# A change to a kernel

A Trainium2 kernel in raw Bass. Each change is traced through the code before it is run; then its result is given, and at the end why.

## The inputs

From the reference program:

~~~python
D_MODEL = 1024
BATCH = 1
SEQ = 1024
DEPTH = 1
DEC_BATCH = 8
DEC_SEQ = 4
PAST_LEN = 8192
PAGE_SIZE = 128
DN_HEADS = 4
DN_DK = 128
DN_DV = 128
DN_CONV = 4
DN_CHUNK = 64
GLA_HEADS = 4
GLA_DK = 64
GLA_DV = 128
GLA_GATE_RANK = 16
GLA_TAU = 16.0
GLA_CHUNK = 64
CONF_DIM = 512
CONF_WIDTH = 31
N_EXPERTS = 64
TOP_K = 8
N_GROUPS = 8
TOPK_GROUPS = 4
EXPERT_FF = 256
SHARED_FF = 256
ROUTE_SCALE = 2.5
MOE_BLOCK = 128
N_BRANCH = 3
BRANCH_DIM = 512
EPS = 1e-6
DN_QK = DN_HEADS * DN_DK
DN_V = DN_HEADS * DN_DV
DN_CONV_CH = 2 * DN_QK + DN_V
GLA_QK = GLA_HEADS * GLA_DK
GLA_V = GLA_HEADS * GLA_DV
IN_SIZES = (DN_CONV_CH, DN_V, DN_HEADS, DN_HEADS, GLA_QK, GLA_QK, GLA_V, GLA_V, GLA_GATE_RANK, 2 * CONF_DIM, N_BRANCH * D_MODEL)
IN_TOTAL = DN_CONV_CH + DN_V + 2 * DN_HEADS + 2 * GLA_QK + 2 * GLA_V + GLA_GATE_RANK + 2 * CONF_DIM + N_BRANCH * D_MODEL
kernel_name = "hybrid_deltanet_gla_conformer_moe_step"
F32 = jnp.float32
~~~

The reference program's inputs, by name, type and shape:

~~~text
x_prompt: float32 [1, 1024, 1024]
x_sample: float32 [8, 4, 1024]
state_delta: float32 [1, 8, 4, 128, 128]
state_delta_conv: float32 [1, 8, 3, 1536]
state_gla: float32 [1, 8, 4, 64, 128]
state_conv: float32 [1, 8, 30, 512]
c_prompt: float32 [1, 1024]
c_sample: float32 [8, 1024]
ada_w: float32 [1, 1024, 6144]
ada_b: float32 [1, 6144]
norm_mix_w: float32 [1, 1024]
w_in: float32 [1, 1024, 7704]
dn_conv_w: float32 [1, 4, 1536]
dn_A_log: float32 [1, 4]
dn_dt_bias: float32 [1, 4]
dn_norm_w: float32 [1, 128]
gla_gate_w: float32 [1, 16, 256]
gla_gate_b: float32 [1, 256]
gla_norm_w: float32 [1, 128]
conf_dw_w: float32 [1, 31, 512]
conf_dw_b: float32 [1, 512]
conf_ln_w: float32 [1, 512]
conf_ln_b: float32 [1, 512]
w_branch: float32 [1, 3, 512, 1024]
w_out: float32 [1, 1024, 1024]
norm_ffn_w: float32 [1, 1024]
router_w: float32 [1, 1024, 64]
router_bias: float32 [1, 64]
exp_w_gate: float32 [1, 64, 1024, 256]
exp_w_up: float32 [1, 64, 1024, 256]
exp_w_down: float32 [1, 64, 256, 1024]
sh_w_gate: float32 [1, 1024, 256]
sh_w_up: float32 [1, 1024, 256]
sh_w_down: float32 [1, 256, 1024]
final_norm_w: float32 [1024]
~~~

## The kernel

This version passes the check below. Parts that the changes do not touch are left out, as marked.

~~~python
from contextlib import ExitStack
import concourse.bass as bass
from concourse import mybir
F32 = mybir.dt.float32
ACT = mybir.ActivationFunctionType
ALU = mybir.AluOpType
AX = mybir.AxisListType
P = 128
D = 1024
KT = D // P
SEQ = 1024
SB, SL = 8, 4
# ... lines 13 to 15 left out
CW = T // NCH
# ... lines 17 to 50 left out
class Steps:
# ... lines 52 to 56 left out
    def end(self, count):
        assert self.n == self.per, (self.n, self.per)
        self.n, self.base = self.first + self.per * count, 0
# ... lines 60 to 78 left out
class Core:
    def __init__(self, nc, ctx, a):
        self.nc, self.ctx, self.a = nc, ctx, a
        self.sems = []
        sb = lambda name, *shape: ctx.enter_context(nc.sbuf_tensor(name, [P, *shape], F32))
        self.xT = sb("xT", KT, T)
        self.x_keep = nc.dram_tensor("x_keep", (P, KT * T), F32, kind="Internal").ap()
        self.big = sb("big", 12 * T + WORK + KT * T)
        self.oT = self.big[:, 0:12 * T].rearrange("p (a b) -> p a b", b=T)
        self.work = self.big[:, 12 * T:12 * T + WORK]
        self.hT = self.big[:, 12 * T + WORK:].rearrange("p (a b) -> p a b", b=T)
        self.ident = sb("ident", P)
        self.ones = sb("ones", P)
        self.pair = sb("pair", LEVELS + 1, C)
        self.causal = sb("causal", C)
        self.causal_s = sb("causal_s", NS)
        self.inseq = sb("inseq", SB)
        self.carry = sb("carry", T)
        self.pick = sb("pick", 3 * H, P)
        self.pick8 = sb("pick8", 8, P)
        self.unit8 = sb("unit8", 8, 8)
        self.prm = sb("prm", P)
        self.mod = sb("mod", 6 * KT, NSEQ)
        self.ps = ctx.enter_context(nc.psum_tensor("ps", [P, 8, 512], F32))
    def sem(self, name):
        self.sems.append(self.nc.alloc_semaphore(name))
        return self.sems[-1]
    def fresh_semaphores(self):
        self.nc.all_engine_barrier()
        self.nc.clear_and_free_semaphores(self.sems)
        self.nc.all_engine_barrier()
# ... lines 110 to 115 stand in the diff
    xin = w.take(9, D)
    junk = k.hT[:, 0:2, 0:D]
    prm_in = w.take(P)
    cin, csl = w.take(D), w.take(D)
    rstd, eps = w.take(NC + 1), w.take(1)
    slots = [k.ada_slots[0], k.ada_slots[1]] + [k.oT[:, 4:12, :].rearrange("p a b -> p (a b)")[:, 4096 + x * AG:4096 + (x + 1) * AG] for x in range(2)]
    x_loaded = [k.sem(f"x_loaded{t}") for t in range(NC + 1)]
    prm_loaded, c_loaded = k.sem("prm_loaded"), k.sem("c_loaded")
    ada_loaded, ada_used = [k.sem(f"ada_loaded{s}") for s in range(4)], k.sem("ada_used")
    consts_done, pool_step = k.sem("consts_done"), k.sem("setup_pool_step")
    silu_done, c_zeroed, eps_ready = k.sem("silu_c_done"), k.sem("c_zeroed"), k.sem("eps_ready")
    x_turned, x_copied, x_copied_v = k.sem("x_turned"), k.sem("x_copied"), k.sem("x_copied_by_vector")
    c_turned, c_copied, p_turned, p_copied = k.sem("c_turned"), k.sem("c_copied"), k.sem("p_turned"), k.sem("p_copied")
    squared, rooted, inverted, rstd_spread, normed = (k.sem("mix_" + x) for x in ("squared", "rooted", "inverted", "rstd_spread", "normed"))
    mod_copied, mod_turned, mod_ready = k.sem("mod_copied"), k.sem("mod_turned"), k.sem("mod_ready")
    ident_done, dstep = k.sem("ident_done"), k.sem("setup_dve_step")
    PARTS = ((0, 4 * P, 7, 0), (4 * P, SEQ, 1, 0), (SEQ, T, 0, P))
    with nc.Block() as block:
        @block.sync
        def _(sp):
            sp.dma_start(cin[0:1, :], a["c_prompt"]).then_inc(c_loaded, 16)
            sp.dma_start(cin[1:NSEQ, :], a["c_sample"]).then_inc(c_loaded, 16)
            for t in range(NC):
                sp.dma_start(xin[:, t, :], a["x_prompt"][0, t * P:(t + 1) * P, :]).then_inc(x_loaded[t], 16)
                if t == 1:
                    for name, n in (("ada_b", 48), ("norm_mix_w", 8), ("norm_ffn_w", 8), ("conf_dw_b", 4), ("conf_ln_w", 4),
                                    ("conf_ln_b", 4), ("dn_norm_w", 1), ("gla_norm_w", 1), ("gla_gate_b", 2)):
                        src = a[name][0].rearrange("(n p) -> n p", p=P)
                        sp.dma_start(prm_in[PRM[name]:PRM[name] + n, :], src).then_inc(prm_loaded, 16)
# ... lines 145 to 158 left out
        def _(g):
            st = Steps(g, pool_step)
            g.memset(eps[:, :], EPS).then_inc(eps_ready, 1)
            st(g.memset(k.ident[:, :], 0.0))
            g.affine_select(out=k.ident[:, :], in_=k.ident[:, :], compare_op=ALU.not_equal, fill=1.0,
                            base=0, pattern=[[-1, P]], channel_multiplier=1).then_inc(ident_done, 1)
            g.memset(k.pair[:, :, :], 0.0)
# ... lines 166 to 174 left out
            for l in range(LEVELS):
                s = 1 << l
                v = k.pair[:, l, :].rearrange("p (b h r) -> p b h r", h=2, r=s)
# ... lines 178 to 181 left out
            for l in range(LEVELS):
                s = 1 << l
                v = k.pair[:, l, :].rearrange("p (b h r) -> p b h r", h=2, r=s)[:, :, 1, :]
# ... lines 185 to 191 left out
            st(g.tensor_copy(k.pair[:, LEVELS, :], k.ident[:, :]))
            for l in range(LEVELS):
                s = 1 << l
                v = k.pair[:, l, :].rearrange("p (b h r) -> p b h r", h=2, r=s)[:, :, 1, :]
# ... lines 196 to 201 left out
            for j in range(8):
                ins = g.tensor_copy(k.pick8[:, j, :], bcast(k.ident[:, j:j + 1], P))
            ins.then_inc(consts_done, 1)
# ... lines 205 to 228 left out
        def _(pe):
            pe.wait_ge(ident_done, 1)
            pe.wait_ge(silu_done, 1)
            for j in range(KT):
                ins = pe.transpose(ps[:, 1, j * 32:(j + 1) * 32], csl[0:32, j * P:(j + 1) * P], k.ident[0:32, 0:32])
            ins.then_inc(c_turned, 1)
            for t in range(NC + 1):
                n = tokens_of(t)
                pe.wait_ge(x_loaded[t], 16)
                if t >= 2:
                    pe.wait_ge(x_copied, t - 1)
                    pe.wait_ge(x_copied_v, t - 1)
                for j in range(KT):
                    ins = pe.transpose(ps[:, 2 + 2 * (t % 2) + j // 4, (j % 4) * P:(j % 4) * P + n], xin[0:n, t, j * P:(j + 1) * P],
                                       k.ident[0:n, 0:n])
                ins.then_inc(x_turned, 1)
                if t == 3:
                    pe.wait_ge(prm_loaded, 160)
                    pe.transpose(ps[:, 0, 0:N_PRM], prm_in[0:N_PRM, :], k.ident[0:N_PRM, 0:N_PRM]).then_inc(p_turned, 1)
            pe.wait_ge(c_copied, 1)
            for x in range(3):
                pe.wait_ge(ada_loaded[x], 16)
                ada_product(k, pe, 6, slots[x], x).then_inc(ada_used, 1)
            pe.wait_ge(inverted, 1)
            for lo, hi, bank, at in PARTS:
                for t in range(lo // P, -(-hi // P)):
                    n = tokens_of(t)
                    ins = pe.matmul(ps[:, bank, at + t * P - lo:at + t * P - lo + n], bcast(rstd[0:n, t:t + 1], P), k.ident[0:n, 0:n],
                                    start=True, stop=True)
                ins.then_inc(rstd_spread, 1)
            for x in range(3, KT):
                pe.wait_ge(ada_loaded[x % 4], 16 * (x // 4 + 1))
                ada_product(k, pe, 6, slots[x % 4], x).then_inc(ada_used, 1)
# ... lines 262 to 267 stand in the diff
            st(v.memset(rstd[:, :], 1.0))
            v.memset(csl[0:32, :], 0.0).then_inc(c_zeroed, 1)
            v.wait_ge(c_turned, 1)
            v.tensor_copy(k.cT[:, :, :].rearrange("p a b -> p (a b)"), ps[:, 1, 0:KT * 32]).then_inc(c_copied, 1)
            for t in range(NC + 1):
                n = tokens_of(t)
                v.wait_ge(x_turned, t + 1)
                v.tensor_copy(k.xT[:, 0:4, t * P:t * P + n], ps[:, 2 + 2 * (t % 2), :].rearrange("p (k n) -> p k n", k=4)[:, :, 0:n])\
                 .then_inc(x_copied_v, 1)
                if t == 3:
                    v.wait_ge(p_turned, 1)
                    v.tensor_copy(k.prm[:, 0:N_PRM], ps[:, 0, 0:N_PRM]).then_inc(p_copied, 1)
            v.wait_ge(rooted, 1)
            v.reciprocal(rstd[:, :], rstd[:, :]).then_inc(inverted, 1)
            v.wait_ge(x_copied, NC + 1)
            v.wait_ge(x_copied_v, NC + 1)
            for p, (lo, hi, bank, at) in enumerate(PARTS):
                v.wait_ge(rstd_spread, p + 1)
                for half in range(2):
                    js = slice(4 * half, 4 * half + 4)
                    ins = v.tensor_tensor(k.hT[:, js, lo:hi], k.xT[:, js, lo:hi],
                                          bcast(ps[:, bank, at:at + hi - lo].unsqueeze(1), 4, hi - lo), ALU.mult)
                ins.then_inc(normed, 1)
            v.wait_ge(mod_turned, 1)
            v.wait_ge(p_copied, 1)
            add_mod(k, v, 0, 2, st).then_inc(mod_ready, 1)
            v.wait_ge(mod_ready, 1)
            v.wait_ge(normed, 3)
            for j in range(5):
                v.tensor_scalar(k.hT[:, j, 0:SEQ], k.hT[:, j, 0:SEQ], k.mod[:, KT + j, 0:1], k.mod[:, j, 0:1], ALU.mult, ALU.add)
# ... lines 298 to 303 left out
def ada_product(k, pe, bank, slot, x):
    for j in range(4):
        ins = pe.matmul(k.ps[32 * j:32 * j + 32, bank, :], k.cT[:, x, :], slot[:, j * 512:(j + 1) * 512],
                        start=(x == 0), stop=(x == KT - 1))
    return ins
def turn_mod(k, pe, bank):
    for u in range(4):
        ins = pe.transpose(k.ps[:, bank, u * P:(u + 1) * P], k.mod_rows[:, u * P:(u + 1) * P], k.ident[:, :])
    return ins
def add_mod(k, v, g, bank, st):
    m = k.mod[:, 16 * g:16 * g + 16, :]
    ins = v.tensor_tensor(m.rearrange("p (j u) s -> p j u s", u=4),
                          k.ps[:, bank, :].rearrange("p (u j s) -> p j u s", u=4, j=4)[:, :, :, 0:NSEQ],
                          bcast(k.prm[:, 16 * g:16 * g + 16].rearrange("p (j u) -> p j u", u=4).unsqueeze(3), 4, 4, NSEQ), ALU.add)
    if g == 1:
        return ins
    st(ins)
    scale = k.mod[:, (1 if g == 0 else 4) * KT:(2 if g == 0 else 5) * KT, :]
    c0 = PRM["norm_mix_w" if g == 0 else "norm_ffn_w"]
    return v.scalar_tensor_tensor(scale, scale, 1.0, bcast(k.prm[:, c0:c0 + KT].unsqueeze(2), KT, NSEQ), ALU.add, ALU.mult)
def delta_project(k):
    nc, a, ps = k.nc, k.a, k.ps
# ... lines 326 to 340 left out
    before = spare.take(DNC, SB, DNK)
# ... lines 342 to 350 left out
    ada_used, mod_copied, mod_turned, mod_added = (k.sem("dn_" + x) for x in ("ada_used", "mod_copied", "mod_turned", "mod_added"))
# ... lines 352 to 379 left out
    with nc.Block() as block:
# ... lines 381 to 401 left out
        def _(pe):
            pe.wait_ge(st_loaded, 32)
            for t in range(DNC):
                pe.transpose(ps[:, 6, t * SB * DNK:(t + 1) * SB * DNK], prev_in[0:SB * DNK, t * P:(t + 1) * P],
                             k.ident[0:SB * DNK, 0:SB * DNK])
            pe.transpose(ps[:, 7, 0:4 * DNC], taps_in, k.ident[64:64 + 4 * DNC, 64:64 + 4 * DNC]).then_inc(st_turned, 1)
# ... lines 408 to 413 left out
            def turn_small():
                pe.wait_ge(st_copied, 2)
                pe.wait_ge(small_copied, 1)
                for t in range(NT9):
                    n = P if t < NC else NS
                    pe.transpose(ps[0:n, 6, t * 2 * H:(t + 1) * 2 * H], k.low[0:2 * H, t * C:t * C + n], k.ident[0:2 * H, 0:2 * H])
# ... lines 420 to 444 left out
                            ada_product(k, pe, 7, k.ada_slots[x % 2], x % KT).then_inc(ada_used, 1)
            for b in range(NBK):
                block_of(b)
            pe.wait_ge(g_ready, 1)
            pe.wait_ge(mod_added, 1)
            flat = k.gcol[:, :, :].rearrange("p t h -> p (t h)")
            pe.matmul(ps[:, 6, 256:256 + NC * H], k.causal[:, :], flat[:, 0:NC * H], start=True, stop=True)
            pe.matmul(ps[0:NS, 6, 256 + NC * H:256 + NT9 * H], k.causal_s[0:NS, :], flat[0:NS, NC * H:NT9 * H], start=True, stop=True)
            pe.matmul(ps[:, 6, 320:320 + NC * H], k.ones[:, :], flat[:, 0:NC * H], start=True, stop=True)
            pe.matmul(ps[0:NS, 6, 320 + NC * H:320 + NT9 * H], same[0:NS, :],
                      flat[0:NS, NC * H:NT9 * H], start=True, stop=True).then_inc(g_summed, 1)
            for b in range(NBK, NBQ):
                block_of(b)
                for x in range(4 * (b - NBK), 4 * (b - NBK) + 4):
                    pe.wait_ge(squared, x + 1)
                    for c in range(NCH):
                        ins = pe.matmul(ps[32 * c:32 * c + 8, 7, 0:CW], k.unit8[:, x, :], sq[:, x % 4, c * CW:(c + 1) * CW],
                                        start=(x == 0), stop=(x == 2 * H - 1))
                    ins.then_inc(sq_summed, 1)
            pe.wait_ge(conv_done[0], NBQ + 1)
            pe.wait_ge(conv_done[1], NBQ + 1)
            pe.wait_ge(emptied[0], NBQ + 1)
            pe.wait_ge(emptied[1], NBQ + 1)
            for t in range(DNC):
                pe.transpose(ps[0:DNK, t // 4, (t % 4) * P:(t % 4 + 1) * P], tails[:, t, 0:DNK], k.ident[:, :])
                ins = pe.transpose(ps[0:SB * DNK, 3 + t // 4, (t % 4) * P:(t % 4 + 1) * P], tails[:, t, DNK:DNK * NSEQ],
                                   k.ident[:, :])
            ins.then_inc(tails_turned, 1)
            pe.wait_ge(sums_copied, 1)
            for t in range(NT9):
# ... lines 475 to 480 stand in the diff
        @block.scalar
        def _(act):
            st = Steps(act, astep)
            act.sem_inc(silu_done, 2)
            act.activation(cin[:, 0, 0:DNK], k.ones[:, 0:DNK], ACT.Copy, scale=0.0).then_inc(emptied[0], 1)
            act.wait_ge(small_done, 1)
            act.wait_ge(low_zeroed, 1)
            for c in range(NCH):
                ins = act.activation(k.low[0:24, c * CW:(c + 1) * CW], ps[32 * c:32 * c + 24, 3, 0:CW], ACT.Copy)
            ins.then_inc(small_copied, 1)
            act.activation(cin[:, 1, 0:DNK], k.ones[:, 0:DNK], ACT.Copy, scale=0.0).then_inc(emptied[1], 1)
            act.wait_ge(st_copied, 2)
            act.wait_ge(gate_in, 1)
            st(act.activation(ea[:, :, :], ea[:, :, :], ACT.Exp, scale=-1.0))
            act.activation(head[:, 2 * H:3 * H], head[:, H:2 * H], ACT.Exp)
            act.activation(beta[:, :, :], ba[:, :, 0:H], ACT.Sigmoid).then_inc(gate_exp, 1)
            act.activation(ea[:, :, :], ea[:, :, :], ACT.Ln, bias=1.0).then_inc(gate_ln, 1)
            def evacuate(i):
                for u in range(2):
                    act.wait_ge(filled[u], i + 1)
                    act.wait_ge(conv_done[u], i + 1)
                    act.activation(chunks(cin[:, u, DNK:DNK + T]), ps[:, 3 * u:3 * u + 3, 0:CW], ACT.Copy)
                    act.activation(cs[:, u, :, 0:DNK], before[:, i * 2 + u, :, :], ACT.Copy)
                    act.activation(cs[:, u, :, DNK:], ps[:, 3 * u + 2, CW - NS:CW].rearrange("p (s l) -> p s l", l=SL),
                                   ACT.Copy).then_inc(emptied[u], 1)
            def silu(i):
                for u in range(2):
                    act.wait_ge(conv_done[u], i + 2)
                    act.activation(k.qkv[:, i * 2 + u, :], acc[:, u, :], ACT.Silu)\
                       .then_inc(silu_done, 1)
# ... lines 511 to 539 left out
        def _(v):
# ... lines 541 to 565 left out
                        x, y = cin[:, u, tap:tap + SEQ], acc[:, u, 0:SEQ]
                        xs, ys = cs[:, u, :, tap:tap + SL], samples(acc[:, u, :])
                        if tap == 0:
                            v.tensor_copy(tails[:, i * 2 + u, 0:DNK], cin[:, u, SEQ:SEQ + DNK])
                            v.tensor_copy(tails[:, i * 2 + u, DNK:].rearrange("p (s r) -> p s r", r=DNK), cs[:, u, :, SL:])
                            v.tensor_scalar(y, x, f, None, ALU.mult)
                            st(v.tensor_scalar(ys, xs, f, None, ALU.mult))
                            continue
                        v.scalar_tensor_tensor(y, x, f, y, ALU.mult, ALU.add)
                        ins = v.scalar_tensor_tensor(ys, xs, f, ys, ALU.mult, ALU.add)
                        if tap < DNK:
                            st(ins)
                    ins.then_inc(conv_done[u], 1)
            for i in range(NBK):
                conv(i)
                if i == 1:
                    v.wait_ge(mod_turned, 1)
                    add_mod(k, v, 1, 6, st).then_inc(mod_added, 1)
            v.wait_ge(g_summed, 1)
            st(v.memset(k.Gcol[:, NC, :], 0.0))
            v.tensor_copy(k.Gcol[:, 0:NC, :], ps[:, 6, 256:256 + NC * H].rearrange("p (t h) -> p t h", h=H))
            v.tensor_copy(k.Gcol[0:NS, NC, :], ps[0:NS, 6, 256 + NC * H:256 + NT9 * H])
            st(v.memset(k.eLast[:, NC, :], 0.0))
            v.tensor_copy(k.eLast[:, 0:NC, :], ps[:, 6, 320:320 + NC * H].rearrange("p (t h) -> p t h", h=H))
            st(v.tensor_copy(k.eLast[0:NS, NC, :], ps[0:NS, 6, 320 + NC * H:320 + NT9 * H]))
            v.tensor_tensor(k.kdec[:, :, :], k.eLast[:, :, :], k.Gcol[:, :, :], ALU.subtract).then_inc(G_copied, 1)
            for b in range(NBK, NBQ):
                conv(b)
            v.wait_ge(sq_summed, 2 * H)
            for c in range(NCH):
# ... lines 596 to 602 stand in the diff
            sums = ps[:, 7, CW:CW + NT9 * 2 * H].rearrange("p (t x) -> p t x", x=2 * H)
            for x, dst in ((0, k.sum_q), (H, k.coef)):
                v.tensor_scalar(dst[:, 0:NC, :], sums[:, 0:NC, x:x + H], EPS, None, ALU.add)
                ins = v.tensor_scalar(dst[0:NS, NC, :], sums[0:NS, NC, x:x + H], EPS, None, ALU.add)
            ins.then_inc(sums_ready, 1)
            v.wait_ge(roots_done, 1)
            st(v.reciprocal(k.coef[:, :, :], k.coef[:, :, :]))
            v.wait_ge(gate_exp, 1)
            st(v.tensor_tensor(k.coef[:, :, :], k.coef[:, :, :], beta[:, :, :], ALU.mult))
            v.wait_ge(G_exp, 1)
            v.tensor_tensor(k.kdec[:, :, :], k.kdec[:, :, :], k.coef[:, :, :], ALU.mult)
            v.wait_ge(tails_turned, 1)
            v.wait_ge(silu_done, 2 * NBQ + 2)
            v.tensor_copy(tails_rows[32:32 + SB * DNK, :].rearrange("p (b n) -> p b n", n=512), ps[0:SB * DNK, 3:6, :])\
             .then_inc(tails_copied, 1)
OUTS = [("y_prompt", (1, SEQ, D)), ("y_sample", (SB, SL, D)),
        ("prompt_state_delta", (1, 1, H, P, P)), ("prompt_state_delta_conv", (1, 1, DNK, DNC * P)),
        ("prompt_state_gla", (1, 1, H, GDK, P)), ("prompt_state_conv", (1, 1, CFK, CFC * P)),
        ("sample_state_delta", (1, SB, H, P, P)), ("sample_state_delta_conv", (1, SB, DNK, DNC * P)),
        ("sample_state_gla", (1, SB, H, GDK, P)), ("sample_state_conv", (1, SB, CFK, CFC * P))]
SW = 36 * SB
FILL = dict(rows=1, products=1, turned1=2, turned0=4, first=2, level=1, levelxy=1, levelx=1, solved=2, new=2, end=2)
PER_CHUNK = 32
GLA_TILES = 12
def delta_rule(k):
    nc, a, ps = k.nc, k.a, k.ps
    w = Area(k.work[:, k.work_after_qkv:])
    k.gla = k.xT
    lo, hi = Area(k.oT[:, 0:4, :].rearrange("p a b -> p (a b)")), Area(k.oT[:, 8:12, :].rearrange("p a b -> p (a b)"))
    ring = k.fill_ring = w.take(3, KT, P)
# ... lines 633 to 638 left out
    x, qe, eGr, S = hi.take(H, C), hi.take(H, C), hi.take(H, C), hi.take(H, C)
# ... lines 640 to 642 left out
    F0 = 6
# ... lines 644 to 659 left out
    fill_filled, fill_drained = k.sem("dr_fill_filled"), k.sem("dr_fill_drained")
# ... lines 661 to 696 left out
    with nc.Block() as block:
# ... lines 698 to 723 left out
        def _(pe):
            fed = [0]
            def fill(to):
                while fed[0] < to:
                    u, j = divmod(fed[0], KT)
                    f, c = divmod(u, NCH)
                    if j == 0:
                        if c == 0:
                            pe.wait_ge(fill_loaded[f % 3], 16 * (f // 3 + 1))
                        if u >= 2:
                            pe.wait_ge(fill_drained, u - 1)
                    ins = pe.matmul(ps[:, F0 + u % 2, 0:CW], ring[:, f % 3, j, :], k.hT[:, j, c * CW:(c + 1) * CW],
# ... lines 736 to 738 left out
                    fed[0] += 1
            for i in range(NC + 1):
# ... lines 741 to 754 left out
                for p in (1, 0):
# ... lines 756 to 760 left out
                    for hh in range(2):
                        h = 2 * p + hh
                        pe.transpose(ps[0:n, 4 + p, 2 * hh * P:(2 * hh + 1) * P], k.qkv[:, H + h, cols], k.ident[:, :])
                        ins = pe.transpose(ps[0:n, 4 + p, (2 * hh + 1) * P:(2 * hh + 2) * P], k.qkv[:, 2 * H + h, cols], k.ident[:, :])
# ... lines 765 to 767 left out
                for p in range(2):
                    pe.wait_ge(prod_done, H * i + 2 * p + 2)
                    for h in (2 * p, 2 * p + 1):
                        ins = pe.transpose(ps[0:n, h, 0:n], lv[0][0:n, h, 0:n], k.ident[0:n, 0:n])
                    ins.then_inc(first_filled, 1)
                fill(filled_by[i, "first"])
                for l in range(1, levels):
# ... lines 775 to 792 left out
                    if l < levels - 1:
                        for p in range(2):
                            pe.wait_ge(level_done, level_at(i, l, p))
                            for hh in range(2):
                                h = 2 * p + hh
                                ins = pe.transpose(ps[0:n, 4 + p, hh * n:(hh + 1) * n], XY[0:n, h, 1, 0:n], k.ident[0:n, 0:n])
# ... lines 799 to 830 left out
            quad = [slice(NS * h, NS * h + NS) for h in range(H)]
            pe.wait_ge(w_done, 2 * NC + 2)
            for h in range(H):
                pe.matmul(ps[quad[h], 0, 0:P], XY[0:NS, h, 1, 0:NS], vs[0:NS, h, :], start=True, stop=False)
            for b in range(SB):
                for h in range(H):
                    ins = pe.matmul(ps[quad[h], 0, 0:P], nwx[:, h, b * NS:(b + 1) * NS], S0[h][:, b, :], start=False, stop=(b == SB - 1))
            ins.then_inc(xs_filled, 1)
            for h in range(H):
                ins = pe.matmul(ps[quad[h], 4, 256:256 + P], k.qkv[:, H + h, SEQ:T], k.ident[:, :], start=True, stop=True)
            ins.then_inc(kq_filled, 1)
            fill(filled_by[NC, "new"])
            pe.wait_ge(xs_done, 1)
            fill(filled_by[NC, "end"])
            pe.wait_ge(qe_done, NC + 1)
            for h in range(H):
                pe.matmul(ps[quad[h], 1, 0:P], am[0:NS, h, 0, 0:NS], x[0:NS, h, :], start=True, stop=False)
            for b in range(SB):
                for h in range(H):
                    ins = pe.matmul(ps[quad[h], 1, 0:P], qex[:, h, b * NS:(b + 1) * NS], S0[h][:, b, :], start=False, stop=(b == SB - 1))
            ins.then_inc(os_filled, 1)
            pe.wait_ge(vexp_ready, 1)
            pe.wait_ge(kdq_done, 1)
            for half in range(2):
                for h in range(H):
                    if half:
                        pe.wait_ge(ss_done, h + 1)
                    pe.matmul(ps[:, SS_BANK[h], :], kdq[quad[h], :], vexp[quad[h], half * 512:(half + 1) * 512],
                              start=True, stop=True).then_inc(ss_filled, 1)
# ... lines 860 to 865 stand in the diff
            def drain(by):
                while (drained[0] + 1) * KT <= by:
                    u = drained[0]
                    f, c = divmod(u, NCH)
                    cs = slice(c * CW, (c + 1) * CW)
                    act.wait_ge(fill_filled, u + 1)
                    dst = k.gla[:, f, cs] if f < 8 else k.oT[:, 4 + f - 8, cs]
                    act.activation(dst, ps[:, F0 + u % 2, 0:CW], ACT.Copy, scale=GDK ** -0.5 if f < 2 else 1.0).then_inc(fill_drained, 1)
                    drained[0] += 1
            for i in range(NC + 1):
                n, levels, cols = tokens(i)
                def key_value(p):
                    act.wait_ge(turned_filled, 2 * i + (1 if p else 2))
                    for hh in range(2):
                        h = 2 * p + hh
                        kk, vv = ps[0:n, 4 + p, 2 * hh * P:(2 * hh + 1) * P], ps[0:n, 4 + p, (2 * hh + 1) * P:(2 * hh + 2) * P]
                        act.activation(ke[0:n, h, :], kk, ACT.Copy, scale=k.eG[0:n, i, h:h + 1])
                        if i < NC:
                            act.activation(kd[0:n, h, :], kk, ACT.Copy, scale=k.kdec[0:n, i, h:h + 1])
                        ins = act.activation(vs[0:n, h, :], vv, ACT.Copy, scale=k.inv_k[0:n, i, h:h + 1])
                    ins.then_inc(kv_done, 1)
                act.wait_ge(arg_done, i + 1)
                act.activation(dec[0:n, :, 0:n], dec[0:n, :, 0:n], ACT.Exp).then_inc(dec_done, 1)
                act.activation(eGr[:, :, 0:n], ps[:, 4, 0:H * n].rearrange("p (h n) -> p h n", h=H), ACT.Exp).then_inc(eg_done, 1)
                drain(filled_by[i, "products"])
                key_value(1)
                drain(filled_by[i, "turned1"])
                key_value(0)
                drain(filled_by[i, "first"])
                for l in range(1, levels):
# ... lines 896 to 939 left out
        def _(g):
# ... lines 941 to 943 left out
            for i in range(NC + 1):
                n, levels, _ = tokens(i)
                g.wait_ge(prod_done, H * (i + 1))
                for l in range(levels):
# ... lines 948 to 952 left out
                    g.tensor_tensor(lv[l % 2][0:n, :, 0:n], am[0:n, :, 1, 0:n], bcast(k.pair[0:n, l, 0:n].unsqueeze(1), H, n), ALU.mult)\
                     .then_inc(level_ready, 1)
        @block.vector
        def _(v):
# ... lines 957 to 960 left out
            for i in range(NC + 1):
                n, levels, cols = tokens(i)
                eye = k.ident[0:n, 0:n]
# ... lines 964 to 1028 left out
def gla_rule(k):
    nc, a, ps = k.nc, k.a, k.ps
# ... lines 1031 to 1045 left out
    S = [carry_w.take(2, P) for _ in range(2)]
# ... lines 1047 to 1053 left out
    B4, B5, F0 = 4, 5, 6
# ... lines 1055 to 1107 left out
    with nc.Block() as block:
# ... lines 1109 to 1133 left out
        def _(pe):
            done = [0]
            def fill(to):
                while done[0] < to:
# ... lines 1138 to 1140 left out
                    bank = F0 + u % 2
# ... lines 1142 to 1149 left out
                    if kind == "gates":
                        pe.wait_ge(k.gw_loaded, 16)
                        ins = pe.matmul(ps[:, bank, 0:CW], gw[:, y, :], k.low[:, cs], start=True, stop=True)
                    elif kind == "q":
                        tt = 4 * y + x
                        n = P if tt < NC else NS
                        ins = pe.transpose(ps[0:H, bank, x * P:x * P + n], k.sum_q[0:n, tt, :], k.ident[0:n, 0:n])
                    elif kind == "sum":
                        pe.wait_ge(squared, x + 1)
                        ins = pe.matmul(ps[0:8, bank, 0:CW], k.unit8[:, x, :], sq[:, x, cs], start=(x == 0), stop=(x == H - 1))
                    elif kind == "spread":
                        ins = pe.matmul(ps[:, bank, 0:CW], k.pick8[:, y, :], fac[:, cs], start=True, stop=True)
                    else:
                        ins = pe.matmul(ps[:, bank, 0:CW], ring[:, tile_of[kind, y] % 3, x, :], k.hT[:, x, cs],
# ... lines 1164 to 1168 left out
            for i in range(NC + 1):
                n, levels, _, cols = tokens(i)
                u = i % 2
                for p in range(2):
# ... lines 1173 to 1189 left out
                    pe.transpose(ps[0:n, B4, 0:P], Kf[p][:, LEVELS, 0:n], k.ident[:, :])
                    for hh in range(2):
                        ins = pe.transpose(ps[0:n, B4, (1 + hh) * P:(2 + hh) * P], k.gla[:, 4 + 2 * p + hh, cols], k.ident[:, :])
# ... lines 1193 to 1201 left out
                            pe.matmul(outs[:, 2 * p:2 * p + 2, b, :], S0[p][:, b, :], pair_q[:, p, b], start=(p == 0 and b == 0), stop=False)
                    for h in range(H):
                        p, hh = divmod(h, 2)
                        pe.wait_ge(at_ready, 4 * i + h + 1)
                        ins = pe.matmul(ps[:, B4, h * NS:(h + 1) * NS], kdv[p][0:NS, 1 + hh, :], AT[h][0:NS, 0:NS],
                                        start=False, stop=(h == H - 1))
                    ins.then_inc(O_filled, 1)
                    pe.wait_ge(S_drained, i + 1)
                    for m in range(SB):
                        p, half = divmod(m, 4)
                        pe.wait_ge(kexp_ready, p + 1)
                        if m == 1:
                            pe.wait_ge(O_drained, i + 2)
                        if m >= 2:
                            pe.wait_ge(s0_renewed, m - 1)
                        for b in range(2):
                            ins = pe.matmul(ps[:, (B5, B4)[m % 2], b * 256:(b + 1) * 256], kexp[p][:, 2 * half + b, :],
                                            kdv[p][:, 1:3, :].rearrange("p a b -> p (a b)"), start=True, stop=True)
                        ins.then_inc(s0_filled, 1)
                        fill(points[i, m])
                    continue
                pe.wait_ge(S_drained, i + 1)
                for h in range(H):
                    p, hh = divmod(h, 2)
                    pe.wait_ge(at_ready, 4 * i + h + 1)
                    pe.matmul(ps[:, B4, h * C:(h + 1) * C], S[p][:, hh, :], E[u][p][:, LEVELS, :], start=True, stop=False)
                    ins = pe.matmul(ps[:, B4, h * C:(h + 1) * C], kdv[p][:, 1 + hh, :], AT[h][:, :], start=False, stop=True)
                ins.then_inc(O_filled, 1)
                for p in range(2):
                    ins = pe.matmul(ps[:, B5, p * 256:(p + 1) * 256], kdv[p][:, 0, :],
# ... lines 1232 to 1237 stand in the diff
            def drain(to):
                while done[0] < len(units) and ends[done[0]] <= to:
                    u = done[0]
                    kind, y, c = units[u]
                    cs = slice(c * CW, (c + 1) * CW)
                    done[0] += 1
                    if not on_act[u]:
                        continue
                    act.wait_ge(filled, u + 1)
                    src_ps = ps[:, F0 + u % 2, 0:CW]
                    if kind == "gates":
                        if y and c == 0:
                            act.wait_ge(bcum_done, 1)
                        act.activation(lg[:, cs], src_ps, ACT.Identity, bias=k.column("gla_gate_b", y)).then_inc(by_act, 1)
                        if c == NCH - 1:
                            act.wait_ge(lg_abs, y + 1)
                            act.activation(ab[:, :], ab[:, :], ACT.Exp, scale=-1.0).then_inc(astep, 1)
                            act.wait_ge(astep, y + 1)
                            act.activation(ab[:, :], ab[:, :], ACT.Ln, bias=1.0).then_inc(lg_ln, 1)
                    elif kind == "z":
                        act.activation(z[:, y, cs], src_ps, ACT.Silu).then_inc(by_act, 1)
                    else:
                        x = y * NCH + c
                        if x >= 2:
                            act.wait_ge(by_dve, drains("glu", (x - 2) // NCH, (x - 2) % NCH))
                        act.activation(sig[:, x % 2, :], src_ps, ACT.Sigmoid).then_inc(by_act, 1)
            def decays(i, p):
                n, u = tokens(i)[0], i % 2
                act.wait_ge(diff_ready, 2 * i + p + 1)
                act.activation(E[u][p][:, :, 0:n], E[u][p][:, :, 0:n], ACT.Abs).then_inc(astep, 1)
# ... lines 1268 to 1340 left out
        def _(v):
            st = Steps(v, dstep)
            done = [0]
            def drain(to):
                while done[0] < len(units) and ends[done[0]] <= to:
# ... lines 1346 to 1351 left out
                    bank = F0 + u % 2
                    v.wait_ge(filled, u + 1)
                    if kind == "q":
                        n = 4 * P if y < 2 else NS
                        v.tensor_scalar(fac[0:H, 4 * y * P:4 * y * P + n], ps[0:H, bank, 0:n], float(P) * EPS, None, ALU.mult)\
                         .then_inc(by_dve, 1)
                    elif kind == "sum":
                        if c == 0:
                            v.wait_ge(by_dve, drains("q", 2, 0))
                        v.scalar_tensor_tensor(fac[0:8, cs], ps[0:8, bank, 0:CW], 1.0 / P, fac[0:8, cs], ALU.mult, ALU.add)\
                         .then_inc(by_dve, 1)
                    elif kind == "spread":
                        v.scalar_tensor_tensor(src[:, y, cs], src[:, y, cs], weight, ps[:, bank, 0:CW], ALU.mult, ALU.mult).then_inc(by_dve, 1)
                    else:
# ... lines 1366 to 1372 left out
                        v.tensor_tensor(glu[:, y, CFK + c * CW:CFK + (c + 1) * CW], ps[:, bank, 0:CW], sig[:, (y * NCH + c) % 2, :], ALU.mult)\
# ... lines 1374 to 1392 left out
            def mask(i, h):
# ... lines 1394 to 1399 left out
                if levels == LEVELS:
                    v.tensor_tensor(pr[0:n], o3, k.pair[0:n, :, 0:n], ALU.mult).then_inc(L_drained, 1)
                else:
                    v.tensor_tensor(pr[0:n, 0:levels], o3[:, 0:levels], k.pair[0:n, 0:levels, 0:n], ALU.mult)
                    v.tensor_tensor(pr[0:n, levels], o3[:, levels], k.pair[0:n, LEVELS, 0:n], ALU.mult).then_inc(L_drained, 1)
# ... lines 1405 to 1470 left out
def conformer_and_merge(k):
    nc, a, ps = k.nc, k.a, k.ps
# ... lines 1473 to 1476 left out
    cs, before, taps = w.take(SB, CFK + SL), w.take(CFC, SB * CFK), w.take(CFK + 1, CFC)
# ... lines 1478 to 1493 left out
    F0 = 6
# ... lines 1495 to 1515 left out
    def bank_of(unit):
        return F0 + order[unit] % 2
# ... lines 1518 to 1526 left out
    with nc.Block() as block:
# ... lines 1528 to 1555 left out
        def _(pe):
            def side(q):
                for unit in SIDE.get(q, ()):
# ... lines 1559 to 1561 left out
                    out = ps[:, F0 + u % 2, 0:CW]
# ... lines 1563 to 1571 left out
                    elif kind == "tail":
                        lo, n = ((SEQ, CFK), (CFK + SEQ, NS))[x]
                        for t in range(CFC):
                            ins = pe.transpose(ps[0:n, F0 + u % 2, t * P:(t + 1) * P], glu[:, t, lo:lo + n], k.ident[:, :])
# ... lines 1576 to 1601 left out
            for q in range(NI):
                pe.wait_ge(w_loaded[q % 2], 32 * (q // 2 + 1) if q else 16)
                gate(q)
                if q == 0:
                    pe.wait_ge(w_loaded[0], 32)
                    pe.wait_ge(st_loaded, 48)
                    for m in range(2):
                        for t in range(CFC):
                            pe.transpose(ps[:, F0 + m, t * HR:(t + 1) * HR], prev_in[0:HR, m, t * P:(t + 1) * P], k.ident[0:HR, 0:HR])
                    pe.transpose(ps[:, 3, 0:NTAP], taps_in[0:NTAP, :], k.ident[0:NTAP, 0:NTAP]).then_inc(st_turned, 1)
# ... lines 1612 to 1649 left out
        def _(v):
# ... lines 1651 to 1665 left out
            def convolve(count):
                for _ in range(count):
# ... lines 1668 to 1689 left out
            def side(q):
                for unit in SIDE.get(q, ()):
# ... lines 1692 to 1695 left out
                    bank = ps[:, bank_of(unit), 0:CW]
                    v.wait_ge(filled, order[unit] + 1)
                    if kind == "sum":
                        ins = v.tensor_scalar(fac[0:8, cs_], bank[0:8], 1.0 / P, EPS, ALU.mult, ALU.add)
                    elif kind == "spread":
                        ins = v.scalar_tensor_tensor(src[:, x, cs_], src[:, x, cs_], weight, bank, ALU.mult, ALU.mult)
                    elif kind == "mean":
                        ins = v.tensor_scalar(mean[:, cs_], bank, 1.0 / (CFC * P), None, ALU.mult)
                    else:
                        ins = v.tensor_scalar(rstd[:, cs_], bank, 1.0 / (CFC * P), EPS, ALU.mult, ALU.add)
# ... lines 1706 to 1708 left out
            for m in range(2):
                v.tensor_copy(before[:, :, m * HR:(m + 1) * HR], ps[:, F0 + m, 0:CFC * HR].rearrange("p (t r) -> p t r", t=CFC))
# ... lines 1711 to 1749 left out
NG, TOPG, EG, TOPK = 8, 4, 8, 8
# ... lines 1751 to 1758 left out
def project_out(k):
    nc, a, ps = k.nc, k.a, k.ps
# ... lines 1761 to 1774 left out
    with nc.Block() as block:
# ... lines 1776 to 1786 left out
            for t in range(NT):
                n = tokens_of(t)
                sp.dma_start(k.y_rows[t * P:t * P + n, :], zero[0:n, :]).then_inc(zeros_stored, 16)
            for rows in (k.y_rows, k.u_rows):
                sp.dma_start(rows[T:ROWS, :], zero).then_inc(zeros_stored, 16)
            sp.wait_ge(shared_loaded, 48)
            sp.wait_ge(zeros_stored, 16 * (NT + 2))
        @block.gpsimd
        def _(g):
            g.memset(eps[:, :], EPS).then_inc(eps_ready, 1)
            g.memset(zero, 0.0).then_inc(zeroed, 1)
        @block.tensor
        def _(pe):
            for m in range(KT):
                b, u = divmod(m, 2)
                pe.wait_ge(w_loaded[b % 2], 16 * (b // 2 + 1))
                if m >= 2:
                    pe.wait_ge(drained, m - 1)
                for c in range(NCH):
                    for j in range(KT):
                        ins = pe.matmul(ps[:, 3 * u + c, 0:CW], ring[:, b % 2, j, u * P:(u + 1) * P],
                                        k.merged[:, j, c * CW:(c + 1) * CW], start=(j == 0), stop=(j == KT - 1))
                ins.then_inc(filled, 1)
            pe.wait_ge(gathered, KT - 2)
            pe.wait_ge(drained, KT - 1)
            for c in range(NCH):
                pe.matmul(ps[:, SUMS[c], 0:CW], k.ones[:, :], acc[:, c * CW:(c + 1) * CW], start=True, stop=False)
            pe.wait_ge(squared, KT)
            for c in range(NCH):
                ins = pe.matmul(ps[:, SUMS[c], 0:CW], k.ones[:, :], sq[:, (KT - 1) % 2, c * CW:(c + 1) * CW], start=False, stop=True)
# ... lines 1817 to 1822 stand in the diff
                for q in range(4):
                    ins = pe.matmul(ps[E_N * (q % 2):E_N * (q % 2) + E_N, 3 + q // 2, 0:LW], rw[:, j, :], k.hT[:, j, q * LW:(q + 1) * LW],
                                    start=(j == 0), stop=(j == KT - 1))
            ins.then_inc(logits, 1)
        @block.scalar
        def _(act):
            act.wait_ge(eps_ready, 1)
            act.activation(warm[:, :], eps[:, :], ACT.Sqrt)
            for m in range(KT):
                act.wait_ge(added, m + 1)
                if m >= 3:
                    act.wait_ge(gathered, m - 2)
                act.activation(sq[:, m % 2, :] if m else acc[:, :], k.xT[:, m, :], ACT.Square).then_inc(squared, 1)
            act.wait_ge(summed, 1)
            act.activation(root[:, 0:2 * CW].rearrange("p (c w) -> p c w", c=2), ps[:, 6:8, 0:CW], ACT.Sqrt, scale=1.0 / D, bias=eps[:, :])\
               .then_inc(rooted, 1)
            act.activation(root[:, 2 * CW:T], ps[:, 0, 0:CW], ACT.Sqrt, scale=1.0 / D, bias=eps[:, :]).then_inc(rooted, 1)
            for j in range(KT):
                act.wait_ge(normed, j + 1)
                act.activation(k.hT[:, j, 0:SEQ], k.hT[:, j, 0:SEQ], ACT.Identity, scale=k.mod[:, 4 * KT + j, 0:1],
                               bias=k.mod[:, 3 * KT + j, 0:1]).then_inc(modulated, 1)
            act.wait_ge(logits, 1)
            for q in (0, 2):
                act.activation(k.logits_T[:, q * LW:(q + 1) * LW], ps[0:E_N, 3 + q // 2, 0:LW], ACT.Copy).then_inc(stopped, 1)
        @block.vector
        def _(v):
            st = Steps(v, dstep)
            for m in range(KT):
                v.wait_ge(filled, m + 1)
                add_gated(v, k, m, 2, ps[:, 3 * (m % 2):3 * (m % 2) + 3, :]).then_inc(drained, 1)
# ... lines 1853 to 1901 left out
def route(k):
    nc, a, ps = k.nc, k.a, k.ps
# ... lines 1904 to 1908 left out
    grp, before = w.take(NT, NG), w.take(NG, NG)
# ... lines 1910 to 1924 left out
    rows = [k.pick8[:, :, :].rearrange("p a b -> p (a b)"), k.pair[:, :, :].rearrange("p a b -> p (a b)")[:, 0:D]]
# ... lines 1926 to 1937 left out
    with nc.Block() as block:
# ... lines 1939 to 1949 left out
        def _(g):
# ... lines 1951 to 1955 left out
            for x in range(4):
                g.tensor_copy(spread[:, x, :].rearrange("p (a b) -> p a b", a=4), bcast(k.ident[:, 32 * x:32 * x + 32].unsqueeze(1), 4, 32))
# ... lines 1958 to 1974 left out
        def _(pe):
            pe.matmul(ps[:, 7, E_N:2 * E_N], k.ones[0:1, :], brow[0:1, :], start=True, stop=True)
            for t in range(NT):
                n = tokens_of(t)
                out = ps[0:n, 6, t * E_N:(t + 1) * E_N] if t < 8 else ps[0:n, 7, 0:E_N]
                ins = pe.transpose(out, logits_T[:, t * P:t * P + n], k.ident[0:E_N, 0:E_N])
            ins.then_inc(q["logits"], 1)
            def turn(t):
                n = tokens_of(t)
                for half in range(2):
# ... lines 1985 to 1987 left out
                    for j in range(4):
                        ins = pe.transpose(ps[0:n, 3 + x % 3, j * P:(j + 1) * P], k.hT[:, 4 * half + j, t * P:t * P + n], k.ident[:, :])
                    ins.then_inc(q["u_turned"], 1)
            def gate_up(i, c):
                f, up = divmod(i, 2)
                bank = 3 * (i // 3) + c
# ... lines 1994 to 1997 left out
                for j in range(KT):
                    ins = pe.matmul(ps[:, bank, 0:CW], (wu if up else wg)[:, j, f * P:(f + 1) * P], k.hT[:, j, c * CW:(c + 1) * CW],
# ... lines 2000 to 2076 left out
        def _(v):
# ... lines 2078 to 2088 left out
            pair = top2.rearrange("p (t g) e -> p t g e", g=NG)
            st(v.tensor_tensor(grp[:, :, :], pair[:, :, :, 0], pair[:, :, :, 1], ALU.add))
# ... lines 2091 to 2178 left out
def shared_down(k, pe, banks, m):
    for c, bank in enumerate(banks):
        for j in range(2):
            ins = pe.matmul(k.ps[:, bank, 0:CW], k.sh_down[:, j, m * P:(m + 1) * P], k.sh_hid[j][:, c * CW:(c + 1) * CW],
# ... lines 2183 to 2185 left out
def experts(k):
    nc, a, ps = k.nc, k.a, k.ps
# ... lines 2188 to 2209 left out
    with nc.Block() as block:
# ... lines 2211 to 2286 left out
        def _(pe):
# ... lines 2288 to 2306 left out
            def turn_hid(n, u):
# ... lines 2308 to 2310 left out
                for j in range(2):
                    ins = pe.transpose(ps[:, 4, j * P:(j + 1) * P], hid[:, u, j * P:(j + 1) * P], k.ident[:, :])
# ... lines 2313 to 2339 left out
        def _(act):
# ... lines 2341 to 2352 left out
            for m in range(SH_DOWN, KT):
                act.wait_ge(tail_filled, m - SH_DOWN + 1)
                for c, bank in enumerate(TAIL_BANKS[m % 2]):
                    ins = act.activation(k.hT[:, m, c * CW:(c + 1) * CW], ps[:, bank, 0:CW], ACT.Copy)
# ... lines 2357 to 2462 left out
def finish_tensor(k, f, pe):
    ps = k.ps
    for x in range(3):
# ... lines 2466 to 2470 left out
        for j in range(KT):
            ins = pe.transpose(ps[0:n, 2 * x + j // 4, (j % 4) * P:(j % 4 + 1) * P], f.spread[x][:, j, :], k.ident[:, :])
        ins.then_inc(f.spread_turned, 1)
    for t in range(NT):
# ... lines 2475 to 2479 left out
        for j in range(KT):
            ins = pe.transpose(ps[0:n, banks_of(t) + j // 4, (j % 4) * P:(j % 4 + 1) * P], k.xT[:, j, t * P:t * P + n], k.ident[:, :])
        ins.then_inc(f.turned, 1)
def finish_scalar(k, f, act):
    ps = k.ps
# ... lines 2485 to 2500 left out
    ps = k.ps
    st = Steps(v, f.dstep)
# ... lines 2503 to 2564 left out
~~~

## The check

Each version is built for the chip and then run in the instruction-level simulator with its race detector on. The run must end, and the outputs must be finite and agree with the reference within bounds. A version can fail by a data race, a semaphore race, a deadlock, NaN or inf, wrong values, a read of memory that it has not written, or a refusal by the build. The simulator fills memory that was never written with NaN and refuses most reads of bytes that still belong to an earlier tile.

## Change 1, to the kernel above

~~~diff
--- before.py
+++ after.py
@@ -110,6 +110,10 @@
         self.sems = []
     def column(self, name, n=0):
         return self.prm[:, PRM[name] + n:PRM[name] + n + 1]
+def keep_array_busy(k, pe, bank, count):
+    moving = k.pair[:, 0:4, :].rearrange("p a b -> p (a b)")
+    for _ in range(count):
+        pe.matmul(k.ps[:, bank, :], k.ident[:, :], moving, start=True, stop=True)
 def setup(k, first_loads):
     nc, a, ps = k.nc, k.a, k.ps
     w = Area(k.work[:, 0:DNC * T])
@@ -262,6 +266,8 @@
             pe.wait_ge(mod_copied, 1)
             pe.wait_ge(x_copied_v, NC + 1)
             turn_mod(k, pe, 2).then_inc(mod_turned, 1)
+            pe.wait_ge(consts_done, 1)
+            keep_array_busy(k, pe, 4, 5)
         @block.vector
         def _(v):
             st = Steps(v, dstep)
@@ -475,6 +481,8 @@
                 n = P if t < NC else NS
                 ins = pe.transpose(ps[0:n, 7, CW + t * 2 * H:CW + (t + 1) * 2 * H], sum_rows[:, t * C:t * C + n], k.ident[0:2 * H, 0:2 * H])
             ins.then_inc(sums_turned, 1)
+            pe.wait_ge(mod_added, 2)
+            keep_array_busy(k, pe, 6, 6)
         @block.gpsimd
         def _(g):
             g.memset(k.low[:, :], 0.0).then_inc(low_zeroed, 1)
@@ -596,7 +604,7 @@
                 ins = v.tensor_copy(sum_rows[:, c * CW:(c + 1) * CW], ps[32 * c:32 * c + 8, 7, 0:CW])
             ins.then_inc(sums_copied, 1)
             v.wait_ge(mod_turned, 2)
-            add_mod(k, v, 2, 6, st)
+            add_mod(k, v, 2, 6, st).then_inc(mod_added, 1)
             v.memset(k.sum_q[:, NC, :], 1.0)
             st(v.memset(k.coef[:, NC, :], 1.0))
             v.wait_ge(sums_turned, 1)
@@ -860,6 +868,8 @@
                 if half == 0:
                     pe.wait_ge(os_copied, 1)
                     pe.transpose(ps[:, 2, 0:P], osr, k.ident[:, :]).then_inc(ot_filled, 1)
+            pe.wait_ge(fill_drained, fed[0] // KT)
+            keep_array_busy(k, pe, F0, 6)
         @block.scalar
         def _(act):
             drained = [0]
@@ -1232,6 +1242,7 @@
                                     kdv[p][:, 1:3, :].rearrange("p a b -> p (a b)"), start=True, stop=True)
                 ins.then_inc(S_filled, 1)
                 fill(points[i, "end"])
+            keep_array_busy(k, pe, 0, 5)
         @block.scalar
         def _(act):
             done = [0]
@@ -1817,6 +1828,7 @@
             ins.then_inc(summed, 1)
             pe.wait_ge(router_loaded, 32)
             pe.wait_ge(drained, KT)
+            keep_array_busy(k, pe, 1, 9)
             pe.wait_ge(sampled, 1)
             for j in range(KT):
                 pe.wait_ge(modulated, j + 1)
~~~

### Trace

1. The hunks in order.
 - New helper `keep_array_busy(k, pe, bank, count)`: `count` matmuls into `ps[:, bank, :]`, stationary `k.ident`, moving `k.pair[:, 0:4, :]`, start and stop both set.
 - `setup`, end of PE: `wait_ge(consts_done, 1)`, 5 matmuls into bank 4.
 - `delta_project`, end of PE: `wait_ge(mod_added, 2)`, 6 matmuls into bank 6.
 - `delta_project`, vector: the third `add_mod` now increments `mod_added`.
 - `delta_rule`, end of PE: `wait_ge(fill_drained, fed[0] // KT)`, 6 matmuls into bank 6 (F0).
 - `gla_rule`, end of PE: 5 matmuls into bank 0, no new wait.
 - `project_out`, PE, after `wait_ge(drained, KT)`: 9 matmuls into bank 1.

2. Operand legality. `self.pair = sb("pair", LEVELS + 1, C)`; `k.pair.rearrange(...)[:, 0:D]` in `route` shows at least 1024 columns per partition, and `k.ident` copies into `k.pair[:, LEVELS, :]`, so C = 128. `[:, 0:4, :]` flattens to 512 contiguous fp32. The output is [128, 512] fp32, exactly one 2 KiB bank, which the Trainium skill (PSUM) gives as the limit for one matmul. K = 128 on both operands, and both are in SBUF. Legal. No SBUF is added.

3. Setup, who writes the operands. `ident` is finished by `ident_done`, which PE waits on first. `pair` is written by gpsimd: memset, the level loops, then `st(g.tensor_copy(k.pair[:, LEVELS, :], ...))` and another level loop. After them come the eight `pick8` copies, the last with `ins.then_inc(consts_done, 1)`. Can that increment come while a Pool core still writes `pair`? The Trainium skill (GPSIMD engine) says that an instruction completes when all eight cores are done, and that core k starts N+1 only when it has finished its share of N. The increment on the last copy therefore follows every core's share of the earlier writes. The only printed increment is this one, so a wait for 1 has one source. No printed gpsimd line waits on PE; lines 205 on are left out.

4. Setup, bank 4. Token tile t uses banks `2 + 2 * (t % 2) + j // 4`: t = 0 gives 2 and 3, t = 1 gives 4 and 5, t = 7 gives 4 and 5, t = 8 gives 2 and 3. The vector engine reads `ps[:, 2 + 2 * (t % 2), :]`, that is bank 4 for odd t, and increments `x_copied_v`. Does PE know that t = 7 was read? `pe.wait_ge(x_copied_v, NC + 1)` stands just above `turn_mod`; it asks for all 9. `PARTS` uses banks 7, 1 and 0, the modulation 6 and 2, `cT` bank 1, parameters bank 0. The scalar copies are left out; their half, `xT[:, 4:8]`, lies in banks 3 and 5 by the transposes. Bank 4 is idle.

5. Delta_project, `mod_added`. Old count: one increment at i = 1 in the vector loop. The new one comes after `v.wait_ge(mod_turned, 2)`. `add_mod` with g = 2 passes `if g == 1`, calls `st(ins)` and returns the `scalar_tensor_tensor` without an increment of its own, so one `.then_inc` is attached and the `st` count is unchanged. Can the earlier `pe.wait_ge(mod_added, 1)` be met by the second increment? No: both come from the vector queue in program order, and the second follows `g_summed`, which PE raises only after that wait.

6. Does the wait for 2 close a cycle? The vector engine reaches the third `add_mod` after `sq_summed` 2 * H and `mod_turned` 2. PE's new wait is after `sums_turned`, directly before `@block.gpsimd`, so every PE increment of this block stands above it. The vector waits after it (`sums_turned`, `roots_done`, `gate_exp`, `G_exp`, `tails_turned`, `silu_done`) need nothing later from PE. No cycle.

7. Delta_project, bank 6 readers. Tap states, small gates and the G sums at 256 and 320 used bank 6 earlier. The second `turn_mod` reaching `add_mod(k, v, 2, 6, st)` fills all 512 columns, so earlier readers had to be done with it. The add reads it, `st` waits, then the final instruction increments `mod_added`; 2 therefore proves the read complete. Vector copies of G also precede it in the queue. The later reads are bank 7 (`sums`) and banks 3 to 5 (`tails_rows`). The tail transposes with 12 tiles reach `3 + 11 // 4` = 5, not 6. `pair` is still a constant here. Clean.

8. Delta_rule, the count. `fed[0]` grows by one per matmul and KT = 8 matmuls make a unit. Tiles 12 times NCH chunks give whole units; with T = 1056 and three chunks (the reads `3 * u:3 * u + 3`) that is 36 units, 288 matmuls. ACT's `drain` increments `fill_drained` once per unit, under `(drained[0] + 1) * KT <= by`, against the same `filled_by` table. If the last `by` were not a multiple of 8, `fed[0] // KT` floors to the same count ACT drains. The final drain call is left out. PE has nothing left that ACT could be waiting for.

9. Delta_rule, bank 6. Units alternate between 6 and 7, and the wait covers every drain, bank 6's included. Is any other reader in bank 6? The state products go to `SS_BANK[h]`, whose definition is left out, and PE does not wait for their final `ss_done`. Were 6 in it, the filler would overwrite a product under the reader. The printed waits before the first half are `vexp_ready` and `kdq_done`; neither directly names `fill_drained`, which a reuse of 6 or 7 would need. Bank 1 is held by `os`, and bank 2 by the transpose between the halves, which leaves 0, 3, 4 and 5 as four banks outside the fill ring. This does not prove the assignment; it stays an open point, with no printed conflict.

10. Gla_rule, bank 0 with no wait. B4 = 4, B5 = 5, fills use 6 and 7, so bank 0 belongs to the level products, read in `mask` as `o3` with `L_drained`. Is the last read, i = NC, known to PE? In the last trip PE runs `pe.wait_ge(at_ready, 4 * i + h + 1)` for h = 0 to 3, ending at 4 * 8 + 4 = 36. AT[h] is formed from `pr`, and `pr` is written by the very instruction that reads `o3`. Thus 36 means that all four heads have left their products. The lines between `pr` and AT are left out; the wait that orders them is taken to stand there. The filler is outside the loop. The `m` products use banks 5 and 4. The unguarded look closes at `at_ready`.

11. Project_out, bank 1. Output m uses banks `3 * (m % 2) + c`: 0 to 2 for even m, 3 to 5 for odd. Bank 1 was last read by m = 6; `pe.wait_ge(drained, KT)` covers it. The sums read by ACT are `ps[:, 6:8]` and `ps[:, 0]`, so bank 1 is not among them; the logits use 3 and 4. The wait pre-exists, and from PE the vector drains need only `filled`, which precedes. Nine more matmuls delay nothing that could block.

12. Project_out, `pair`. Has it been overwritten? `g.memset(zero, 0.0)` runs in this block unordered with PE, and the place of `zero` is left out. The printed reuse of `pair` as scratch is in `route`, a later block, through `rows`. No printed line puts `zero` in it.

13. Written bits and values. Each filler overwrites with start set, so it clears the bits of its bank; no accumulation group is open in bank 4, 6, 6, 0 or 1 at those points, and later groups begin with start. The data are finite masks and nothing reads them.

14. Weighing. Every bank is released by a wait the filler follows; the riskiest new access is bank 0 in `gla_rule`, closed by `pe.wait_ge(at_ready, 4 * i + h + 1)` at 36. The residue is `SS_BANK` and `zero`, unseen, either of which would give a race. The forecast is that the version passes.

Verdict before the run: it passes the check (chance of passing: 84 in 100).

### Result

The version passed the check. It also gave the right result on a Trainium2 chip.

## Why change 1 passed

A near version failed with a data race:

~~~text
PsumBankConflict: PSUM bank conflict (core 0): PE WRITE(ps) and the earlier DVE READ(ps) both use PSUM bank 0, partitions 0-31, and nothing orders them: the earlier instruction is DVE instruction #20 and engine PE is only synchronized with DVE instructions through #14.
Prior Instruction I-425 : DVE TensorTensor out=[dt.float32@big_set+35840:[[39040, 128], [1056, 4], [1, 32]]] in=[dt.float32@xT_set+5248:[[8448, 128], [1056, 4], [1, 32]], dt.float32@ps_set+128:[[4096, 128], [0, 4], [1, 32]]] op=AluOpType.mult  update:S[mix_normed]++1
[cut]
~~~

From that version to this one:

~~~diff
--- before.py
+++ after.py
@@ -268,5 +268,5 @@
             turn_mod(k, pe, 2).then_inc(mod_turned, 1)
             pe.wait_ge(consts_done, 1)
-            keep_array_busy(k, pe, 0, 5)
+            keep_array_busy(k, pe, 4, 5)
         @block.vector
         def _(v):
@@ -482,4 +482,5 @@
                 ins = pe.transpose(ps[0:n, 7, CW + t * 2 * H:CW + (t + 1) * 2 * H], sum_rows[:, t * C:t * C + n], k.ident[0:2 * H, 0:2 * H])
             ins.then_inc(sums_turned, 1)
+            pe.wait_ge(mod_added, 2)
             keep_array_busy(k, pe, 6, 6)
         @block.gpsimd
@@ -604,5 +605,5 @@
             ins.then_inc(sums_copied, 1)
             v.wait_ge(mod_turned, 2)
-            add_mod(k, v, 2, 6, st)
+            add_mod(k, v, 2, 6, st).then_inc(mod_added, 1)
             v.memset(k.sum_q[:, NC, :], 1.0)
             st(v.memset(k.coef[:, NC, :], 1.0))
~~~

The rule comes from the message and the PSUM skill page: a PE write and a DVE read of one bank × quadrant must be ordered. What orders them here is code.

The easiest place to break was the end of `setup`. `PARTS` ends with `(SEQ, T, 0, P)`, so bank 0 holds the spread rstd of the sample tokens at column 128, and the vector engine multiplies it into `k.hT`, then increments `normed`. No printed PE line waits for `normed`.

The near version had `keep_array_busy(k, pe, 0, 5)`. Its message names that pair: the prior DVE read is `ps_set+128` with `xT_set+5248`. Since 5248 = 4 × 1056 + 1024, this is the second half of the last part, and it carries `mix_normed`. PE was synchronized with DVE only through #14, while the read is #20.

This version writes bank 4. The printed vector reads of bank 4 are the copies for odd t, the last at t = 7. `pe.wait_ge(x_copied_v, NC + 1)` asks for all 9 copies and stands before the filler, so those reads are complete. `PARTS` uses banks 7, 1 and 0 and never 4. `pe.wait_ge(consts_done, 1)` covers the operand `k.pair`.

The trace in hindsight. Step 4 decided it: it listed the banks of `PARTS` and closed bank 4 with the wait for 9 vector copies, although step 14 named bank 0 in `gla_rule` as the riskiest access. The result settles the doubts left open in step 9 (`SS_BANK`) and step 12 (the place of `zero`): neither made a fault in the simulator. Steps 8, 9, 10 and 12 rested partly on left-out lines; step 10's path from `pr` to `AT` was inferred from data flow, not printed.

To carry over. When filler matmuls are added after a stage, list every read and write of the chosen PSUM bank by the other engines and find what orders each one before the filler, such as a PE wait that proves it complete; a PE wait on an earlier step of the same vector queue does not cover a later read.
